# A change to a kernel

A Trainium2 kernel in raw Bass. Each change is traced through the code before it is run; then its result is given, and at the end why.

## The inputs

From the reference program:

~~~python
D_MODEL = 1024
BATCH = 1
SEQ = 512
DEPTH = 2
GRID_W = 64
CTX_LEN = 256
N_EVEN = (DEPTH + 1) // 2
N_ODD = DEPTH // 2
EPS = 1e-6
ML_HEADS = 4
ML_DK = 64
ML_DV = 128
ML_CHUNK = 64
SC_WIDTH = D_MODEL // 2
CONV_K = 3
HYB_SIZES = (ML_HEADS * ML_DK, ML_HEADS * ML_DK, ML_HEADS * ML_DV, ML_HEADS * ML_DV, 4 * ML_HEADS, SC_WIDTH, SC_WIDTH, SC_WIDTH)
HYB_IN = sum(HYB_SIZES)
HYB_OUT = ML_HEADS * ML_DV + SC_WIDTH
ATT_HEADS = 16
KV_HEADS = 4
HEAD_DIM = 64
ATT_IN = (ATT_HEADS + 2 * KV_HEADS) * HEAD_DIM
Q_BLOCK = 128
ROPE_THETA = 10000.0
MLP_HIDDEN = 4 * D_MODEL
MEM_LEN = 256
ROPE_THETA_2 = 500000.0
MLA_HEADS = 8
MLA_NOPE = 64
MLA_ROPE = 32
MLA_V = 64
MLA_Q_LORA = 384
MLA_KV_LORA = 256
DIFF_HEADS = 8
DIFF_D = 64
DIFF_ROT = DIFF_D // 4
MEM_HEADS = 4
MEM_HD = 128
N_BRANCH = 3
D_FF = 4 * D_MODEL
DEEPNORM_ALPHA = (2 * DEPTH) ** 0.25
DEEPNORM_BETA = (8 * DEPTH) ** -0.25
LN_EPS = 1e-5
MLA_OUT = MLA_HEADS * MLA_V
DIFF_QK = DIFF_HEADS * 2 * DIFF_D
def setup_inputs(seed=0):
    out = dict(first_inputs(seed))
    for name, value in second_inputs(seed + 1).items():
        if name != "x":
            out[name + "_2"] = value
    return out
def setup_inputs(seed=0):
    import zlib
    import numpy as np
    out = dict(_drawn_inputs(seed))
    spreads = {}
    factors = {'mlstm_norm_g': 5.931,
     'q_norm_g': 8.0,
     'k_norm_g': 8.0,
     'b_gate_2': 8.0,
     'mla_q_norm_2': 8.0,
     'mla_kv_norm_2': 8.0,
     'mla_w_uq_2': 3.527,
     'diff_lambda_2': 5.394,
     'diff_subln_2': 8.0}
    for name, (base, spread) in spreads.items():
        noise = np.random.default_rng([zlib.crc32(name.encode()), seed]).standard_normal(out[name].shape)
        drawn = base * np.exp(spread * noise) if base else spread * noise
        out[name] = __import__('jax').numpy.asarray(drawn.astype(out[name].dtype))
    for name, factor in factors.items():
        out[name] = (out[name] * factor).astype(out[name].dtype)
    return out
~~~

## The kernel

This version passes the check below. Parts that the changes do not touch are left out, as marked.

~~~python
from contextlib import ExitStack, contextmanager
import concourse.bass as bass
from concourse import mybir
F32, F32R, I32 = mybir.dt.float32, mybir.dt.float32r, mybir.dt.int32
ACT, ALU, AXX, AXXY = mybir.ActivationFunctionType, mybir.AluOpType, mybir.AxisListType.X, mybir.AxisListType.XY
P = 128
D, KT = 1024, 8
CTX, SEQ = 256, 512
TOK = CTX + SEQ
HALF = TOK // 2
X0 = CTX
EPS, LN_EPS = 1e-6, 1e-5
# ... lines 13 to 20 left out
QUARTERS = 4
# ... lines 22 to 26 left out
class Count:
    def __init__(self, credit=0):
        self.base, self.k = credit, 0
    def next(self, n=1):
        self.k += n
        return self.base + self.k
# ... lines 33 to 37 left out
        self.scored, self.exps_done, self.maxima_ready, self.combined = Count(), Count(), Count(), Count()
        self.high_done, self.low_ready, self.raw_done, self.turned_ready = Count(), Count(), Count(), Count()
        self.operands_ready, self.values_ready = Count(), Count()
        self.output_done, self.roots_done, self.diag_ready, self.scaled = Count(), Count(), Count(), Count()
class Tiles:
    def __init__(self, done, entered, free=None):
        self.done, self.entered, self.free = done, entered, free
        self.at, self.count, self.uses = 0, Count(), [Count() for _ in range(4)]
# ... lines 46 to 49 left out
    def take(self, pe):
        b, uses = self.reserve()
        pe.wait_ge(self.free[b], uses)
        return b
    def look(self, eng):
        b = self.at % 4
        self.at += 1
        eng.wait_ge(self.done, self.count.next())
        return b
    def skip(self, n=1):
        self.at += n
        self.count.next(n)
@contextmanager
def repeat(eng, trips, tiles, n_tiles, counts=(), chain=None):
# ... lines 64 to 72 left out
    tiles.at = 0
# ... lines 74 to 85 left out
    tiles.at = 0
    for (c, s), (b, k) in zip(pairs, starts):
        c.base, c.k = b, k + trips * s
def build(nc, a, out, n_blocks, extra):
    with ExitStack() as ctx:
        def sb(name, shape, dt=F32):
            return ctx.enter_context(nc.sbuf_tensor(name, shape, dt))
        def sem(name):
            return ctx.enter_context(nc.semaphore(name))
        psum = ctx.enter_context(nc.psum_tensor("psum", [P, 8, 512], F32))
        X = sb("X", [P, KT, TOK])
        Hh, Hl = sb("Hh", [P, KT, TOK], F32R), sb("Hl", [P, KT, TOK], F32R)
        Gh, Gl = sb("Gh", [P, KT, TOK], F32R), sb("Gl", [P, KT, TOK], F32R)
        raw = sb("raw", [P, 2, WORDS])
        Wh, Wl = sb("Wh", [P, 2, WORDS], F32R), sb("Wl", [P, 2, WORDS], F32R)
        M = sb("M", [P, 4096])
# ... lines 102 to 107 left out
        S0, S1 = sb("S0", [P, 512]), sb("S1", [P, 512])
        tab = sb("tab", [P, 4 * SEQ])
        const = sb("const", [P, CONST_COLS])
        ident, ones, bones, rot0, rot1, rot2 = (const[:, i * P:(i + 1) * P] for i in range(6))
# ... lines 112 to 121 left out
        soft = sb("soft", [P, 12])
# ... lines 123 to 126 left out
        w_landed = [sem("w_landed0"), sem("w_landed1")]
        w_high, w_low = sem("w_high"), sem("w_low")
        tile_done = sem("tile_done")
        bank_free = [sem(f"bank_free{b}") for b in range(4)]
        acc_done, acc_free = sem("acc_done"), sem("acc_free")
        handed, hand_free = sem("handed"), sem("hand_free")
        v_chain, a_chain = sem("v_chain"), sem("a_chain")
        for_pe, for_act = sem("for_pe"), sem("for_act")
        consts_loaded = sem("consts_loaded")
        loaded, layer_loaded, stored = sem("loaded"), sem("layer_loaded"), sem("stored")
        masks_loaded = sem("masks_loaded")
        ada_landed = [sem(f"ada_landed{s}") for s in range(4)]
        stage_landed = [sem(f"stage_landed{s}") for s in range(ADA_SLOTS)]
        ada_used, ada_summed = sem("ada_used"), sem("ada_summed")
        x_final, loops_entered = sem("x_final"), sem("loops_entered")
        layer_used, rows_done, sines = sem("layer_used"), sem("rows_done"), sem("sines")
        scored, exps_done, maxima_ready, combined = sem("scored"), sem("exps_done"), sem("maxima_ready"), sem("combined")
        high_done, low_ready, raw_done, turned_ready = sem("high_done"), sem("low_ready"), sem("raw_done"), sem("turned_ready")
# ... lines 145 to 150 stand in the diff
        head_values_high, head_values_ready = sem("head_values_high"), sem("head_values_ready")
        head_high, head_summed = sem("head_high"), sem("head_summed")
        block = ctx.enter_context(nc.Block())
        ada_read = []
        started_at = {"first": [], "latent": []}
        names = dict(locals())
        pe_program(nc, block, names, n_blocks)
        @block.sync
        def _(sp):
            sp.dma_start(vec[:], a["vec"]).then_inc(consts_loaded, 16)
            sp.dma_start(const[:], a["const"]).then_inc(consts_loaded, 16)
            for n in range(ADA_FIRST):
                if n == 4:
                    for dst, src in ((X[:, :, 0:CTX], a["ctxT"].rearrange("(k p) t -> p k t", p=P)),
                                     (X[:, :, X0:TOK], a["xT"].rearrange("(k p) t -> p k t", p=P))):
# ... lines 166 to 190 left out
            for k in range(KT):
                sp.wait_ge(x_final, 3 * KT + k + 1)
                sp.dma_start(out[k * P:(k + 1) * P, :], X[:, k, X0:TOK]).then_inc(stored, 16)
# ... lines 194 to 197 left out
def pool_program(nc, block, v, n_blocks):
    raw, Wh, Wl, stage, soft = (v[n] for n in ("raw", "Wh", "Wl", "stage", "soft"))
    @block.gpsimd
    def _(pool):
        converted, shares = [0], Count()
# ... lines 203 to 207 left out
        def low_blocks(until):
            while converted[0] < until:
                n = converted[0]
                if n % 2 == 0 and until - n >= 4:
                    with pool.Fori(n // 2, until // 2) as i:
                        for s in range(2):
                            low_block(2 * i + s, s)
                    converted[0] = until // 2 * 2
                else:
# ... lines 217 to 229 stand in the diff
            s, j = n % 16 % 3, n % 2
            for c in range(2):
                e = stage[:, s, c * SEQ:(c + 1) * SEQ]
                pool.tensor_scalar(e, e, soft[:, 4 * j + 2 + c:4 * j + 3 + c], None, ALU.mult).then_inc(v["combined"], 1)
        low_blocks(n_blocks)
VEC, LVEC = {}, {}
# ... lines 236 to 239 left out
    at = 0
# ... lines 241 to 247 left out
        lo, hi = max(t0, p0), min(t0 + n, p0 + pn)
# ... lines 249 to 260 left out
def hybrid_scratch(v):
    M = v["M"]
    return [M[:, i * TOK:(i + 1) * TOK] for i in (1, 2, 3)] + [M[:, 3328:4096]]
def gate_rows(v, d):
    M = v["M"]
# ... lines 266 to 272 left out
def latent_scratch(v):
    M = v["M"]
    kv, kv_sq, q_sq = ([M[:, t * SEQ:(t + 1) * SEQ] for t in ts] for ts in ((0, 1), (2, 3), (4, 5, 6)))
    return kv, kv_sq, q_sq, M[:, 7 * SEQ:8 * SEQ], v["sc"][:, 48:52], v["sc"][:, 52:56]
def layer_norm_scratch(v):
    M, sc = v["M"], v["sc"]
    scaled = [M[:, i * SEQ:(i + 1) * SEQ] for i in range(KT)]
# ... lines 280 to 282 left out
def norm_scratch(v, at):
    M = v["M"]
# ... lines 285 to 293 left out
def act_program(nc, block, v, n_blocks, extra):
    X, M, hand, raw, Wh, psum, vec, lvec, sc, tab = (v[n] for n in ("X", "M", "hand", "raw", "Wh", "psum", "vec", "lvec", "sc", "tab"))
    S0, S1, D32 = v["S0"], v["S1"], v["D32"]
    handed, hand_free, a_chain, for_act = v["handed"], v["hand_free"], v["a_chain"], v["for_act"]
    @block.scalar
    def _(act):
        tiles = Tiles(v["tile_done"], v["loops_entered"])
# ... lines 301 to 303 left out
        def next_weights():
# ... lines 305 to 307 left out
            act.activation(Wh[:, s], raw[:, s], ACT.Copy).then_inc(v["w_high"], 1)
# ... lines 309 to 328 left out
        def head_begun():
            nonlocal point
            for j, (t0, n) in enumerate(ALL_SEGS):
                b = tiles.look(act)
                act.activation(v["Gh"][0:64, 7, t0:t0 + n], psum[0:64, b, 0:n], ACT.Copy, scale=0.125).then_inc(v["head_high"], 1)
                act.activation(v["Kh"][0:64, t0:t0 + n], psum[64:128, b, 0:n], ACT.Copy).then_inc(v["head_high"], 1)
# ... lines 335 to 369 left out
        def shifted_layer_norm(bcol, residual, followed=True):
# ... lines 371 to 374 left out
            for k in range(KT):
                act.wait_ge(for_act, wants.next())
                bias = v["lvec"][:, bcol + k:bcol + k + 1]
# ... lines 378 to 388 left out
        def shifted_rms(segs, layer, which, at=1024):
# ... lines 390 to 397 left out
            scaled = norm_scratch(v, at)
# ... lines 399 to 454 left out
        for tt in range(6):
# ... lines 456 to 479 left out
        for h in range(ML_HEADS):
# ... lines 481 to 486 left out
            for group, n in ((0, CTX), (1, SEQ)):
                tiles.skip(2)
                for step, (kt, dirs) in enumerate(ML_KEYS[group]):
                    act.wait_ge(for_act, wants.next())
                    for d in dirs:
                        lo, hi, dg = ml_range(group, kt, d)
                        S, j = (S0, 0) if d == "f" else (S1, 1)
                        bias = dict(bias=v["acol"][:, j, kt, h:h + 1])
# ... lines 495 to 528 left out
        diff_counts = DiffCounts()
# ... lines 530 to 546 left out
        act.sem_inc(v["exps_done"], 2)
# ... lines 548 to 552 left out
def second_act(act, v, tiles, used, used_centred, give, from_bank, loop, l, mlp, shifted_layer_norm, wants,
               next_weights, diff_counts):
    lvec, sc, psum = v["lvec"], v["sc"], v["psum"]
    def gate_from(b, i, m):
        at = LVEC["b_gate"] + i * KT + m
        from_bank(b, SEQ, ACT.Sigmoid, bias=lvec[:, at:at + 1])
    def gate(i, m):
        gate_from(used(), i, m)
    def high_sums(ms):
        act.wait_ge(v["for_act"], wants.next())
        for m in ms:
            act.activation(v["Gh"][:, m, X0:TOK], v["M"][:, m * SEQ:(m + 1) * SEQ], ACT.Copy).then_inc(v["high_done"], 1)
# ... lines 565 to 576 left out
    kv, kv_sq, q_sq, _, _, _ = latent_scratch(v)
    act.wait_ge(v["layer_loaded"], 64 + 16 * l)
    def latent_queries(t):
# ... lines 580 to 582 left out
        act.activation(q_sq[t], psum[:, b, :], ACT.Square).then_inc(v["handed"], 1)
# ... lines 584 to 590 left out
    from_bank(tiles.look(act), 4, ACT.Sqrt, scale=1.0 / 256, bias=sc[:, 60:61])
# ... lines 592 to 600 left out
    diff_act(act, v, tiles, next_weights, gate_from, diff_counts)
    branch(1, False, True)
    memory_act(act, v, tiles, next_weights, gate, diff_counts)
# ... lines 604 to 611 left out
def attention_views(v):
    flat = v["stage"].rearrange("p s c -> p (s c)")
    exps = [flat[:, 1536 * s:1536 * (s + 1)] for s in range(2)]
    k32, k2 = v["tab"][:, 0:TOK], v["tab"][:, TOK:2 * TOK]
    M = v["M"]
    q_raw, q_sq = ([M[:, (t + j) * SEQ:(t + j + 1) * SEQ] for j in range(2)] for t in (2, 4))
# ... lines 618 to 624 stand in the diff
def attention_act(act, v, tiles, next_weights, counts):
# ... lines 626 to 649 stand in the diff
            c = slice(j * HALF, (j + 1) * HALF)
            act.activation(k32[:, c], psum[:, b, 0:HALF], ACT.Copy)
            act.activation(k2[:, c], psum[:, b, 0:HALF], ACT.Square).then_inc(v["raw_done"], 1)
        next_weights()
    def queries(t):
        b = tiles.look(act)
        act.activation(q_raw[t], psum[:, b, :], ACT.Copy, scale=vec[:, VEC["qg"]:VEC["qg"] + 1])
        act.activation(q_sq[t], psum[:, b, :], ACT.Square).then_inc(v["raw_done"], 1)
        next_weights()
    def values():
        for j in range(2):
            b = tiles.look(act)
            act.activation(v_raw[:, j * HALF:(j + 1) * HALF], psum[:, b, 0:HALF], ACT.Copy).then_inc(v["raw_done"], 1)
        next_weights()
    def root(n):
        b = tiles.look(act)
        act.activation(roots[:, 0:n], psum[:, b, 0:n], ACT.Sqrt, scale=1.0 / 64, bias=v["sc"][:, 60:61]).then_inc(v["roots_done"], 1)
    def high_keys():
        act.activation(Kh[:], k32, ACT.Copy).then_inc(v["high_done"], 1)
    def high_queries(t):
        act.activation(Qh[:], q_raw[t], ACT.Copy).then_inc(v["high_done"], 1)
    def high_values():
        for c, n in ((0, 4), (4, 2)):
            b = tiles.look(act)
            act.activation(Vh[:, c:c + n, :], psum[:, b, 0:n * P].rearrange("p (k d) -> p k d", d=P), ACT.Copy).then_inc(v["high_done"], 1)
# ... lines 675 to 726 left out
def latent_act(act, v, tiles, from_bank, next_weights, gate_from, gate, counts):
    psum, X, stage, soft, S0 = (v[n] for n in ("psum", "X", "stage", "soft", "S0"))
    root_q = latent_scratch(v)[4]
    Hh, Gh, Kh, Qh, Vh = (v[n] for n in ("Hh", "Gh", "Kh", "Qh", "Vh"))
    def exps(n):
# ... lines 732 to 736 left out
        last.then_inc(v["exps_done"], 1)
    def raw_queries():
        b = tiles.look(act)
        act.activation(S0[0:96, :], psum[0:96, b, :], ACT.Copy, scale=96 ** -0.5).then_inc(v["raw_done"], 1)
    def keys_and_raw_values(head):
        b = tiles.look(act)
        r = 4 + 2 * (head % 2)
        act.activation(Kh[0:64, 0:SEQ], psum[0:64, b, :], ACT.Copy).then_inc(v["high_done"], 1)
        act.activation(X[:, r:r + 2, 0:CTX], psum[:, b, :].rearrange("p (a t) -> p a t", t=CTX), ACT.Copy).then_inc(v["raw_done"], 1)
    def high_queries():
        act.wait_ge(v["turned_ready"], counts.turned_ready.next())
        act.activation(Qh[0:96, :], S0[0:96, :], ACT.Copy).then_inc(v["high_done"], 1)
    def high_values():
        b = tiles.look(act)
        act.activation(Vh[:, 0:4, :], psum[:, b, :].rearrange("p (a d) -> p a d", d=P), ACT.Copy).then_inc(v["high_done"], 1)
    def high_weights(qt):
        b = tiles.look(act)
        act.activation(Hh[:, qt // 2:KT:2, qt % 2 * P:(qt % 2 + 1) * P], psum[:, b, :].rearrange("p (a q) -> p a q", q=P),
                       ACT.Copy).then_inc(v["high_done"], 1)
    def high_output(head):
        b = tiles.look(act)
        rows = slice(64 * (head % 2), 64 * (head % 2) + 64)
        act.activation(Gh[rows, head // 2, X0:TOK], psum[64:128, b, :], ACT.Copy).then_inc(v["high_done"], 1)
# ... lines 760 to 764 left out
    def high_twin(c):
        act.wait_ge(v["turned_ready"], counts.turned_ready.next())
        act.activation((Qh[:], Kh[:, 0:SEQ])[c].rearrange("p (a t) -> p a t", t=CTX), X[:, 2 * c:2 * c + 2, 0:CTX],
                       ACT.Copy).then_inc(v["high_done"], 1)
    take_twin(0, 64 ** -0.5)
    raw_queries()
    from_bank(tiles.look(act), 4, ACT.Sqrt, scale=1.0 / 384, bias=v["sc"][:, 60:61])
# ... lines 772 to 777 left out
        more, before = h < 7, h > 0
# ... lines 779 to 803 left out
def diff_act(act, v, tiles, next_weights, gate_from, counts):
    psum, X, stage, soft, S0, S1 = (v[n] for n in ("psum", "X", "stage", "soft", "S0", "S1"))
    Hh, Gh, Kh, Qh, Vh = (v[n] for n in ("Hh", "Gh", "Kh", "Qh", "Vh"))
    def halves(x):
        return x.rearrange("p (a t) -> p a t", t=CTX)
    def exps(n):
        s, j = n % 3, n % 2
        act.wait_ge(v["maxima_ready"], counts.maxima_ready.next())
        for c in range(2):
            last = act.activation(stage[:, s, c * SEQ:(c + 1) * SEQ], psum[:, 4 + 2 * j + c, :], ACT.Exp,
                                  bias=soft[:, 4 * j + c:4 * j + c + 1], accum_out=soft[:, 4 * j + 2 + c:4 * j + 3 + c])
# ... lines 815 to 835 left out
    def output():
        b = tiles.look(act)
        act.activation(S0[:], psum[:, b, :], ACT.Copy)
        act.activation(S1[:], psum[:, b, :], ACT.Square).then_inc(v["output_done"], 1)
# ... lines 840 to 846 left out
        more, before = h < 7, h > 0
# ... lines 848 to 890 left out
def memory_act(act, v, tiles, next_weights, gate, counts):
    psum, X, stage, soft, sc = (v[n] for n in ("psum", "X", "stage", "soft", "sc"))
    Hh, Gh, Kh, Qh, Vh = (v[n] for n in ("Hh", "Gh", "Kh", "Qh", "Vh"))
    def exps(h):
        for i in range(2):
            act.wait_ge(v["maxima_ready"], counts.maxima_ready.next())
            for a in range(2):
                c, q = 4 * (h % 2) + 2 * i + a, 2 * i + a
                last = act.activation(stage[:, h % 3, q * CTX:(q + 1) * CTX], psum[:, 4 + 2 * (h % 2) + i, a * CTX:(a + 1) * CTX], ACT.Exp,
                                      bias=soft[:, c:c + 1], accum_out=sc[:, 20 + c:21 + c])
        last.then_inc(v["exps_done"], 1)
    def high(dst, src):
        act.activation(dst, src, ACT.Copy).then_inc(v["high_done"], 1)
# ... lines 904 to 941 left out
def pe_program(nc, block, v, n_blocks):
    Hh, Hl, Gh, Gl, Wh, Wl = (v[n] for n in ("Hh", "Hl", "Gh", "Gl", "Wh", "Wl"))
    Ph, Pl, Qh, Ql, Kh, Kl, Vh, Vl = (v[n] for n in ("Ph", "Pl", "Qh", "Ql", "Kh", "Kl", "Vh", "Vl"))
    psum, S0, S1, M, tab, diag, onesr = (v[n] for n in ("psum", "S0", "S1", "M", "tab", "diag", "onesr"))
    ones, bones, ident, rot0, rot1, rot2 = (v[n] for n in ("ones", "bones", "ident", "rot0", "rot1", "rot2"))
    @block.tensor
    def _(pe):
        tiles = Tiles(v["tile_done"], v["loops_entered"], v["bank_free"])
        n_block, low, ready, acc = [0], Count(2 * QUARTERS), Count(), Count()
        repeated = [0]
        def blocks_started():
            return n_block[0] + repeated[0]
# ... lines 954 to 983 left out
            mm.then_inc(v["tile_done"], 1)
        def project_block(act, segs, per_k=None, ks=range(KT)):
# ... lines 986 to 988 left out
        def project_first(*segs_of):
# ... lines 990 to 1000 left out
                            mm.then_inc(v["tile_done"], 1)
        def exact(dst_rows, n, lhsT, rhs):
            b = tiles.take(pe)
            pe.matmul(psum[0:dst_rows, b, 0:n], lhsT, rhs, start=True, stop=True).then_inc(v["tile_done"], 1)
# ... lines 1005 to 1022 left out
                column_sums(tiles.take(pe), 0, S0).then_inc(v["tile_done"], 1)
# ... lines 1024 to 1034 left out
            column_sums(b, 12, last_squares(v)).then_inc(v["tile_done"], 1)
# ... lines 1036 to 1050 left out
            mm.then_inc(v["tile_done"], 1)
# ... lines 1052 to 1065 left out
                        mm.then_inc(v["tile_done"], 1)
# ... lines 1067 to 1090 left out
        def ada_products(q):
            b = tiles.take(pe)
            for j in range(2):
# ... lines 1094 to 1103 left out
                for k in range(KT):
                    rows = slice(32 * (k % 4), 32 * (k % 4) + 32)
# ... lines 1106 to 1110 left out
                    mm.then_inc(v["tile_done"], 1)
# ... lines 1112 to 1118 left out
            mm.then_inc(v["tile_done"], 1)
# ... lines 1120 to 1142 left out
                    mm.then_inc(v["tile_done"], 1)
# ... lines 1144 to 1168 left out
        for h in range(ML_HEADS):
# ... lines 1170 to 1184 left out
                        head_spread(tiles.take(pe), j, v["tile_done"])
# ... lines 1186 to 1189 left out
                head_sums(tiles.take(pe), v["tile_done"])
# ... lines 1191 to 1197 left out
            for group, g0, n in ((0, 0, CTX), (1, X0, SEQ)):
# ... lines 1199 to 1203 left out
                def values(kt, d, count):
# ... lines 1205 to 1211 left out
                    c, first, last = slice(lo, hi), d not in started, count
# ... lines 1213 to 1223 left out
                            True, True).then_inc(v["tile_done"], 1)
# ... lines 1225 to 1241 left out
                mm.then_inc(v["tile_done"], 1)
# ... lines 1243 to 1254 left out
        for part in parts:
            output_part((3,), *part)
        ada(point)
        for m in range(2, KT):
            project_block(G, ALL_SEGS)
        rms_stats(ALL_SEGS)
# ... lines 1261 to 1267 stand in the diff
        rms_stats(X_SEGS)
        mlp(X_SEGS)
        for l in range(2):
            _, kv_sq, q_sq, kv_diag, _, _ = latent_scratch(v)
            def square_sums(squares):
                wait_ready()
                column_sums(tiles.take(pe), 0, squares).then_inc(v["tile_done"], 1)
            if l == 0:
                project_first(X_SEGS)
                project_block(H, X_SEGS)
            else:
                project_first(X_SEGS, X_SEGS)
            project_block(H, X_SEGS)
            square_sums(kv_sq[0])
            project_block(H, X_SEGS)
            wait_ready()
            exact(96, SEQ, rot1[0:96, 0:96], S0[0:96, :])
# ... lines 1285 to 1288 left out
            exact(P, 2, ones[0:64, :], v["sc"][0:64, 16:18])
            project_block(H, X_SEGS)
            project_block(H, X_SEGS)
            wait_ready()
            cq = [tuple(g[:, 4 + t, X0:TOK] for g in G) for t in range(3)]
            latent_pe(pe, v, tiles, weights, project_block, mm3, exact, cq, n_block, lambda: square_sums(q_sq[0]), diff_counts, blocks_started)
            tools = tiles, weights, project, project_block, wait_ready, mm3, psum, v["tile_done"]
            branch(pe, tools, H, G, True, lambda: None)
            last_spread = diff_pe(pe, v, tiles, weights, project_block, mm3, exact, diff_counts)
            branch(pe, tools, H, G, False, last_spread)
            memory_pe(pe, v, tiles, project_block, mm3, diff_counts)
            branch(pe, tools, H, G, True, lambda: None)
            for m in range(KT):
                project_block(G, X_SEGS, per_k=1 if m == 0 else 0, ks=OUT_ORDER)
                centre(m)
# ... lines 1304 to 1318 stand in the diff
            pe.wait_ge(v["operands_ready"], counts.operands_ready.next())
        for c in range(2):
            k = slice(c * HALF, (c + 1) * HALF)
            for i, (x, y) in enumerate(((Qh, Kh), (Qh, Kl), (Ql, Kh))):
                for a in range(2):
                    rows = slice(64 * a, 64 * a + 64)
                    mm = pe.matmul(psum[:, 4 + 2 * a + c, 0:HALF], x[rows, q], y[rows, k], start=i == 0, stop=i == 2)
                    if i == 2:
                        mm.then_inc(v["scored"], 1)
# ... lines 1328 to 1342 stand in the diff
        dst = psum[:, b, :].rearrange("p (a q) -> p a q", a=2)
        for kt in range(6):
            w = [g[:, 2 * kt:2 * kt + 2, 0:CTX] if kt < 4 else p[:, kt - 4, :].rearrange("p (a q) -> p a q", a=2)
                 for g, p in zip(G, (Ph, Pl))]
            mm = mm3(dst, (Vh[:, kt, :], Vl[:, kt, :]), w, kt == 0, kt == 5)
        mm.then_inc(v["tile_done"], 1)
    def keys():
        project_block(H, ALL_SEGS)
    def queries():
        project_block(H, X_SEGS)
# ... lines 1353 to 1355 left out
        at = 0
# ... lines 1357 to 1363 left out
        mm.then_inc(v["tile_done"], 1)
# ... lines 1365 to 1369 left out
    def rotated_keys():
        pe.wait_ge(v["keys_scaled"], keys_scaled.next())
# ... lines 1372 to 1374 left out
    def turned_values():
        pe.wait_ge(v["raw_done"], counts.raw_done.next(2))
        for c, n in ((0, 4), (4, 2)):
            b = tiles.take(pe)
            for i in range(n):
                mm = pe.transpose(psum[:, b, i * P:(i + 1) * P], v_raw[:, (c + i) * P:(c + i + 1) * P], ident)
            mm.then_inc(v["tile_done"], 1)
    project_first(ALL_SEGS, X_SEGS)
# ... lines 1383 to 1388 left out
    square_sums(1)
    turned_values()
    for g in range(4):
        more = g < 3
        for u in range(8):
# ... lines 1394 to 1402 stand in the diff
                rotated_queries(1)
                if more:
                    keys()
            if u == 1 and g == 2:
                turned_values()
            if more:
# ... lines 1409 to 1414 left out
                    queries()
                if u == 5:
                    rotated_keys()
                if u == 6:
                    rotated_queries(0)
# ... lines 1420 to 1428 stand in the diff
    Ph, Pl, Wh, Wl = (v[n] for n in ("Ph", "Pl", "Wh", "Wl"))
    def scores(n):
        j = n % 2
        v["started_at"]["latent"].append(blocks_started())
        pe.wait_ge(v["exps_done"], counts.exps_done.next())
        for c in range(2):
            q = slice((2 * j + c) * P, (2 * j + c + 1) * P)
            mm3(psum[:, 4 + 2 * j + c, :], (Qh[0:96, q], Ql[0:96, q]), (Kh[0:96, 0:SEQ], Kl[0:96, 0:SEQ]),
                True, True).then_inc(v["scored"], 1)
    def queries():
# ... lines 1439 to 1442 left out
        for k in range(3):
            mm = mm3(psum[0:96, b, :], (uq[0][:, k], uq[1][:, k]), cq[k], k == 0, k == 2)
        mm.then_inc(v["tile_done"], 1)
# ... lines 1446 to 1454 left out
        mm.then_inc(v["tile_done"], 1)
    def turned_values(head):
        b = tiles.take(pe)
        for tt in range(4):
            mm = pe.transpose(psum[:, b, tt * P:(tt + 1) * P], X[:, 4 + 2 * (head % 2) + tt // 2, tt % 2 * P:(tt % 2 + 1) * P], ident)
        mm.then_inc(v["tile_done"], 1)
    def turned_weights(n):
        for c in range(2):
            b = tiles.take(pe)
            pe.wait_ge(v["combined"], counts.combined.next())
# ... lines 1465 to 1467 left out
            mm.then_inc(v["tile_done"], 1)
    def output():
        b = tiles.take(pe)
        pe.wait_ge(v["values_ready"], counts.values_ready.next())
        pe.wait_ge(v["low_ready"], counts.low_ready.next())
        dst = psum[:, b, :].rearrange("p (a t) -> p a t", a=2)
        for kt in range(4):
            mm = mm3(dst, (Vh[:, kt, :], Vl[:, kt, :]), tuple(x[:, 2 * kt:2 * kt + 2, 0:CTX] for x in (Hh, Hl)), kt == 0, kt == 3)
        mm.then_inc(v["tile_done"], 1)
# ... lines 1477 to 1486 left out
        more, before = h < 7, h > 0
# ... lines 1488 to 1511 left out
def diff_pe(pe, v, tiles, weights, project_block, mm3, exact, counts):
    psum, X, stage, S1, diag = (v[n] for n in ("psum", "X", "stage", "S1", "diag"))
    Hh, Hl, Qh, Ql, Kh, Kl, Vh, Vl = (v[n] for n in ("Hh", "Hl", "Qh", "Ql", "Kh", "Kl", "Vh", "Vl"))
    ones, ident, rot2 = v["ones"], v["ident"], v["rot2"]
    def scores(n):
        j, q = n % 2, slice(n % 4 * P, (n % 4 + 1) * P)
        pe.wait_ge(v["exps_done"], counts.exps_done.next())
        for i, (x, y) in enumerate(((Qh, Kh), (Qh, Kl), (Ql, Kh))):
            for c in range(2):
                rows = slice(64 * c, 64 * c + 64)
# ... lines 1522 to 1524 left out
    def turned_weights(n, b=None):
        b = tiles.take(pe) if b is None else b
        pe.wait_ge(v["combined"], counts.combined.next())
        for kt in range(4):
            mm = pe.transpose(psum[:, b, kt * P:(kt + 1) * P], stage[:, n % 3, kt * P:(kt + 1) * P], ident)
        mm.then_inc(v["tile_done"], 1)
# ... lines 1531 to 1536 left out
        for tt in range(4):
            mm = pe.transpose(psum[:, b, tt * P:(tt + 1) * P], X[:, 6 + tt // 2, tt % 2 * P:(tt % 2 + 1) * P], ident)
        mm.then_inc(v["tile_done"], 1)
    def output():
        b = tiles.take(pe)
        pe.wait_ge(v["values_ready"], counts.values_ready.next())
        pe.wait_ge(v["low_ready"], counts.low_ready.next())
        dst = psum[:, b, :].rearrange("p (a t) -> p a t", a=2)
        for kt in range(4):
            mm = mm3(dst, (Vh[:, kt, :], Vl[:, kt, :]), tuple(x[:, 2 * kt:2 * kt + 2, 0:CTX] for x in (Hh, Hl)), kt == 0, kt == 3)
        mm.then_inc(v["tile_done"], 1)
# ... lines 1548 to 1552 left out
        mm.then_inc(v["tile_done"], 1)
# ... lines 1554 to 1567 left out
        mm.then_inc(v["tile_done"], 1)
# ... lines 1569 to 1573 left out
        for tt in range(2):
            mm = pe.transpose(psum[:, b, tt * P:(tt + 1) * P], X[:, 6, tt * P:(tt + 1) * P], ident)
        mm.then_inc(v["tile_done"], 1)
# ... lines 1577 to 1580 left out
            pe.matmul(psum[:, b, :], ones, diag[:].rearrange("p b q -> p (b q)"), start=True, stop=True).then_inc(v["tile_done"], 1)
        return issue
    for h in range(8):
        more, before = h < 7, h > 0
# ... lines 1585 to 1613 left out
def memory_pe(pe, v, tiles, project_block, mm3, counts):
    psum, X, stage, ident = (v[n] for n in ("psum", "X", "stage", "ident"))
# ... lines 1616 to 1633 left out
            mm.then_inc(v["tile_done"], 1)
    def output(h):
        b = tiles.take(pe)
        pe.wait_ge(v["values_ready"], counts.values_ready.next())
        pe.wait_ge(v["low_ready"], counts.low_ready.next())
        dst = psum[:, b, :].rearrange("p (a t) -> p a t", a=2)
        for kt in range(2):
            at = 4 * (h % 2) + 2 * kt
            mm = mm3(dst, (Vh[:, kt, :], Vl[:, kt, :]), tuple(x[:, at:at + 2, 0:CTX] for x in H), kt == 0, kt == 1)
        mm.then_inc(v["tile_done"], 1)
# ... lines 1644 to 1646 left out
        for tt in range(2):
            mm = pe.transpose(psum[:, b, tt * P:(tt + 1) * P], X[:, 6, tt * P:(tt + 1) * P], ident)
        mm.then_inc(v["tile_done"], 1)
# ... lines 1650 to 1666 left out
def branch(pe, tools, H, G, paired, between=None):
    tiles, weights, project, project_block, wait_ready, mm3, psum, tile_done = tools
    for m in range(0, KT, 2):
# ... lines 1670 to 1675 left out
        if begun:
# ... lines 1677 to 1679 left out
            def half(w, j):
# ... lines 1681 to 1702 left out
def dve_program(nc, block, v, a, out):
    X, M, tab, hand, psum, S0, S1 = (v[n] for n in ("X", "M", "tab", "hand", "psum", "S0", "S1"))
    Hh, Hl, Gh, Gl, Kh, Kl, Qh, Ql, Vh, Vl, Ph, Pl = (v[n] for n in ("Hh", "Hl", "Gh", "Gl", "Kh", "Kl", "Qh", "Ql", "Vh", "Vl", "Ph", "Pl"))
    vec, lvec, mod, sc, ident, ones, diag, acol = (v[n] for n in ("vec", "lvec", "mod", "sc", "ident", "ones", "diag", "acol"))
# ... lines 1707 to 1709 left out
    def _(dve):
        tiles = Tiles(v["tile_done"], v["loops_entered"])
# ... lines 1712 to 1714 left out
        def do(ins):
            ins.then_inc(chain_sem, 1)
            dve.wait_ge(chain_sem, chain.next())
        def tt(dst, x, y, op):
            do(dve.tensor_tensor(dst, x, y, op))
# ... lines 1720 to 1731 left out
        def take(n, p=slice(0, P)):
            dve.wait_ge(v["handed"], took.next())
            s = slot[0] % 2
            slot[0] += 1
            return hand[p, s, 0:n]
        def give_back():
            dve.sem_inc(v["hand_free"], 1)
        def look():
            b = tiles.look(dve)
            return b
        def free(b):
            dve.sem_inc(v["bank_free"][b], 1)
        def tt_last(b, dst, x, y, op):
            dve.tensor_tensor(dst, x, y, op).then_inc(v["bank_free"][b], 1)
# ... lines 1746 to 1768 left out
        def rms(segs, layer, which, at=1024):
# ... lines 1770 to 1785 left out
            for k in range(KT + 1):
                if k < KT:
                    for lo, hi, c in parts:
                        if k == 0:
                            dve.wait_ge(v["spread_done"], spread.next())
                        last = dve.scalar_tensor_tensor(out=T[k % 3][:, lo:hi], in0=X[:, k, lo:hi], scalar=A[:, 8 * c + k:8 * c + k + 1],
                                                        in1=psum[:, 5 - c, 0:hi - lo], op0=ALU.mult, op1=ALU.mult)
                    last.then_inc(v["for_act"], 1)
                if k > 0:
                    dve.wait_ge(v["handed"], took.next())
                    for lo, hi, c in parts:
                        last = dve.scalar_tensor_tensor(out=Hl[:, k - 1, lo:hi], in0=T[(k - 1) % 3][:, lo:hi],
# ... lines 1798 to 1838 left out
        def layer_norm(gcol, bcol, residual, followed=True):
# ... lines 1840 to 1857 left out
            for k in range(KT + followed):
# ... lines 1859 to 1867 left out
                if k > 0 and followed:
                    dve.wait_ge(v["handed"], took.next())
                    last = dve.scalar_tensor_tensor(out=Hl[:, k - 1, X0:TOK], in0=T[(k - 1) % 4], scalar=lvec[:, bcol + k - 1:bcol + k],
# ... lines 1871 to 1876 left out
        def add_gated(m, segs, part, followed=False):
            for t0, n in segs:
                b = look()
                if part is None:
                    last = dve.scalar_tensor_tensor(out=X[:, m, t0:t0 + n], in0=X[:, m, t0:t0 + n], scalar=1.0, in1=psum[:, b, 0:n],
                                                    op0=ALU.mult, op1=ALU.add)
                else:
                    for lo, hi, c in parts_of(t0, n):
                        last = dve.scalar_tensor_tensor(out=X[:, m, lo:hi], in0=psum[:, b, lo - t0:hi - t0], scalar=mod[:, part, m, c:c + 1],
# ... lines 1886 to 2178 left out
        diff_counts = DiffCounts()
# ... lines 2180 to 2232 left out
        for l in range(2):
            dve.wait_ge(v["layer_loaded"], 64 + 16 * l)
            kv, kv_sq, q_sq, kv_diag, root_q, root_kv = latent_scratch(v)
# ... lines 2236 to 2266 left out
            dve.tensor_tensor(kv_diag.rearrange("p (b q) -> p b q", q=P), ident.unsqueeze(1).broadcast_to([P, 4, P]),
                              root_kv.unsqueeze(2).broadcast_to([P, 4, P]), ALU.mult).then_inc(v["for_pe"], 1)
# ... lines 2269 to 2298 left out
            def low_sums(ms):
                for m in ms:
                    dve.wait_ge(v["high_done"], diff_counts.high_done.next())
# ... lines 2302 to 2335 left out
            for m in range(KT):
                b = look()
                stt(X[:, m, X0:TOK], X[:, m, X0:TOK], ALPHA, psum[:, b, :], ALU.mult, ALU.add)
# ... lines 2339 to 2344 left out
                centred_sums(m)
            layer_norm(LVEC["ln2_g"], LVEC["ln2_b"], False, followed=l == 0)
            dve.sem_inc(v["layer_used"], 1)
def attention_dve(dve, v, look, free, do, tt, tt_last, ts, stt, counts):
    psum, vec, S0, ident, M = (v[n] for n in ("psum", "vec", "S0", "ident", "M"))
# ... lines 2350 to 2355 stand in the diff
        for a in range(2):
            dve.wait_ge(v["scored"], counts.scored.next(3 if a == 0 else 1))
            do(dve.tensor_reduce(neg[:, a:a + 1], psum[:, 4 + 2 * a:6 + 2 * a, 0:HALF], AXXY, ALU.max, negate=True))
            dve.tensor_tensor(bias[:, a:a + 1], neg[:, a:a + 1], root_q[g % 2][t][:, 2 * qt + a:2 * qt + a + 1],
# ... lines 2360 to 2366 stand in the diff
        for i in range(3):
            b = look()
            high()
            low, bank = key_rows(Gl, Pl, i, u % 4), psum[:, b, :].rearrange("p (k q) -> p k q", q=P)
            if i < 2:
                tt_last(b, low, bank, key_rows(Gh, Ph, i, u % 4).bitcast(F32), ALU.subtract)
            else:
# ... lines 2374 to 2391 stand in the diff
            dve.wait_ge(v["raw_done"], counts.raw_done.next())
            free(b)
    def inverse_roots(g, t):
        b = look()
        dve.wait_ge(v["roots_done"], counts.roots_done.next())
        free(b)
        n = 14 if t == 0 else 8
        do(dve.reciprocal(roots[:, 0:n], roots[:, 0:n]))
        ts(root_q[g % 2][t], roots[:, n - 8:n], 64 ** -0.5, ALU.mult)
        if t == 0:
            dve.tensor_tensor(diag, ident.unsqueeze(1).broadcast_to([P, 6, P]), roots[:, 0:6].unsqueeze(2).broadcast_to([P, 6, P]),
                              ALU.mult).then_inc(v["diag_ready"], 1)
    def scale_keys():
        for j in range(2):
            b = look()
            k = k32[:, j * HALF:(j + 1) * HALF]
            stt(k, k, vec[:, VEC["kg"]:VEC["kg"] + 1], psum[:, b, 0:HALF], ALU.mult, ALU.mult)
            free(b)
        dve.sem_inc(v["keys_scaled"], 1)
# ... lines 2411 to 2418 left out
    def low_queries(t):
        high()
        dve.tensor_tensor(Ql[:], q_raw[t], Qh[:].bitcast(F32), ALU.subtract).then_inc(v["operands_ready"], 1)
# ... lines 2422 to 2441 left out
    for g in range(4):
        more = g < 3
        for u in range(8):
# ... lines 2445 to 2447 left out
            combine(u)
            if u == 3:
                low_queries(1)
            if u == 7 and more:
                low_keys()
# ... lines 2453 to 2460 stand in the diff
                turn(q_raw[1])
                if more:
                    raw_taken(2)
            if u == 1 and g == 2:
                low_values()
            if more:
# ... lines 2467 to 2473 left out
                if u == 5:
                    turn(k32[:, X0:TOK])
                if u == 6:
                    turn(q_raw[0])
                    inverse_roots(g + 1, 1)
# ... lines 2479 to 2484 stand in the diff
    Hh, Hl, Gh, Gl, Kh, Kl, Qh, Ql, Vh, Vl = (v[n] for n in ("Hh", "Hl", "Gh", "Gl", "Kh", "Kl", "Qh", "Ql", "Vh", "Vl"))
    X = v["X"]
    sinM, cosM, sinD, cosD = tables
    def maxima(n):
        j = n % 2
        dve.wait_ge(v["scored"], counts.scored.next(2))
        largest = soft[:, 4 * j:4 * j + 2]
        do(dve.tensor_reduce(largest, psum[:, 4 + 2 * j:6 + 2 * j, :], AXX, ALU.max, negate=True))
        dve.tensor_tensor(largest, largest, root_q[:, 2 * j:2 * j + 2], ALU.mult).then_inc(v["maxima_ready"], 1)
    def divide(n):
        s, j = n % 3, n % 2
        dve.wait_ge(v["exps_done"], counts.exps_done.next())
        over = soft[:, 4 * j + 2:4 * j + 4]
        dve.reciprocal(over, over).then_inc(v["shares_ready"], 1)
    def high():
        dve.wait_ge(v["high_done"], counts.high_done.next())
# ... lines 2501 to 2515 left out
    def low_keys(first=False):
# ... lines 2517 to 2537 left out
        at = (slice(None), slice(qt // 2, KT, 2), slice(qt % 2 * P, (qt % 2 + 1) * P))
# ... lines 2539 to 2543 left out
    def low_output(head):
        b = look()
        high()
        rows = slice(64 * (head % 2), 64 * (head % 2) + 64)
# ... lines 2548 to 2563 left out
        hi, lo = (x.rearrange("p (a t) -> p a t", t=CTX) for x in ((Qh[:], Ql[:]), (Kh[:, 0:SEQ], Kl[:, 0:SEQ]))[c])
# ... lines 2565 to 2580 left out
        more, before = h < 7, h > 0
# ... lines 2582 to 2610 left out
def diff_dve(dve, v, look, free, do, tt, tt_last, ts, stt, tables, neg_lam, gain, gate, for_pe, counts):
    psum, X, stage, soft, S0, ident = (v[n] for n in ("psum", "X", "stage", "soft", "S0", "ident"))
    Hh, Hl, Gh, Gl, Kh, Kl, Qh, Ql, Vh, Vl = (v[n] for n in ("Hh", "Hl", "Gh", "Gl", "Kh", "Kl", "Qh", "Ql", "Vh", "Vl"))
# ... lines 2614 to 2623 left out
    def combine(n):
# ... lines 2625 to 2629 left out
        first, second = stage[:, s, 0:SEQ], stage[:, s, SEQ:2 * SEQ]
# ... lines 2631 to 2633 left out
    def high():
        dve.wait_ge(v["high_done"], counts.high_done.next())
    def low_weights(qt, b):
        high()
        at = (slice(None), slice(qt // 2, KT, 2), slice(qt % 2 * P, (qt % 2 + 1) * P))
# ... lines 2639 to 2656 left out
        hi, lo = ((Qh[:], Ql[:]), (Kh[:, 0:SEQ], Kl[:, 0:SEQ]))[c]
# ... lines 2658 to 2678 left out
        dve.sem_inc(v["scaled"], 1)
# ... lines 2680 to 2684 left out
    for h in range(8):
        more, before = h < 7, h > 0
# ... lines 2687 to 2726 left out
        else:
            low_memory()
            operands_complete()
            first = gate()
# ... lines 2731 to 2743 left out
def memory_dve(dve, v, look, free, do, tt, ts, stt, gate, for_pe, counts):
    psum, stage, soft, sc = (v[n] for n in ("psum", "stage", "soft", "sc"))
    Hh, Hl, Gh, Gl, Kh, Kl, Qh, Ql, Vh, Vl = (v[n] for n in ("Hh", "Hl", "Gh", "Gl", "Kh", "Kl", "Qh", "Ql", "Vh", "Vl"))
# ... lines 2747 to 2758 left out
            dve.tensor_scalar(e, e, over[:, q:q + 1], None, ALU.mult).then_inc(v["combined"], 1)
    def low(dst, src, hi):
# ... lines 2761 to 2783 left out
        at = slice(4 * (h % 2) + i, 4 * (h % 2) + 4, 2)
# ... lines 2785 to 2818 left out
    def block(m, cols, rows=slice(None), width=P):
# ... lines 2820 to 2880 left out
        first = branch(0, slice(0, 512), True)
# ... lines 2882 to 2979 left out
~~~

## The check

Each version is built for the chip and then run in the instruction-level simulator with its race detector on. The run must end, and the outputs must be finite and agree with the reference within bounds. A version can fail by a data race, a semaphore race, a deadlock, NaN or inf, wrong values, a read of memory that it has not written, or a refusal by the build. The simulator fills memory that was never written with NaN and refuses most reads of bytes that still belong to an earlier tile. The race detector takes semaphore waits and drains, with what follows from them, as order. Queue order serves between TensorE's matmuls and transposes, except in the row-tile case below; on another engine it does not order a compute instruction's write after an earlier compute instruction's read, whatever the distance. It also counts as data races, when nothing orders them, two engines on one PSUM bank and 32-partition quadrant, reads included; two matmuls from different row tiles of one tiling mode into one bank and quadrant; and two Pool instructions in which different Q7 cores both read or both write the same 16 partitions, the cores being counted from each operand's start partition. A wait on an engine's compute instruction covers its earlier compute instructions. Most reads of SBUF or PSUM bytes last written under another tensor's name are refused, padding included.

## Change 1, to the kernel above

~~~diff
--- before.py
+++ after.py
@@ -145,6 +145,7 @@
         operands_ready, values_ready = sem("operands_ready"), sem("values_ready")
         output_done, roots_done, diag_ready, scaled = sem("output_done"), sem("roots_done"), sem("diag_ready"), sem("scaled")
         keys_scaled = sem("keys_scaled")
+        sums_inverted, outputs_scaled = sem("sums_inverted"), sem("outputs_scaled")
         shares_ready = sem("shares_ready")
         spread_done, squared = sem("spread_done"), sem("squared")
         value_block_done, head_values_done = sem("value_block_done"), sem("head_values_done")
@@ -217,13 +218,6 @@
                     low_block(n, n % 2)
                     converted[0] += 1
         pool.sem_inc(v["w_low"], 2 * QUARTERS)
-        exp, total = attention_views(v)[0], attention_views(v)[8]
-        for u, started in enumerate(v["started_at"]["first"]):
-            low_blocks(started + 2)
-            pool.wait_ge(v["shares_ready"], shares.next())
-            for a in range(2):
-                e = exp[u % 2][:, TOK * a:TOK * (a + 1)]
-                pool.tensor_scalar(e, e, total[u % 2][:, a:a + 1], None, ALU.mult).then_inc(v["combined"], 1)
         for n, started in enumerate(v["started_at"]["latent"]):
             low_blocks(started + 2)
             pool.wait_ge(v["shares_ready"], shares.next())
@@ -618,7 +612,7 @@
     v_raw = M[:, 6 * SEQ:6 * SEQ + TOK]
     soft = v["ada_sum"][:, 0, :]
     root_q = [[soft[:, 20 + 16 * p + 8 * t:28 + 16 * p + 8 * t] for t in range(2)] for p in range(2)]
-    return exps, k32, k2, q_raw, q_sq, v_raw, soft[:, 12:14], soft[:, 14:16], (soft[:, 16:18], soft[:, 66:68]), soft[:, 52:66], root_q
+    return exps, k32, k2, q_raw, q_sq, v_raw, soft[:, 12:14], soft[:, 14:16], [soft[:, 68 + 2 * s:70 + 2 * s] for s in range(4)], soft[:, 52:66], root_q
 def key_rows(wide, narrow, i, qt):
     q = slice(qt % 2 * P, (qt % 2 + 1) * P)
     return wide[:, 4 * i:4 * i + 4, q] if i < 2 else narrow[:].rearrange("p k (a q) -> p (k a) q", a=2)[:, :, q]
@@ -626,24 +620,23 @@
     psum, vec = v["psum"], v["vec"]
     Gh, Ph, Kh, Qh, Vh = (v[n] for n in ("Gh", "Ph", "Kh", "Qh", "Vh"))
     exp, k32, k2, q_raw, q_sq, v_raw, neg, bias, total, roots, root_q = attention_views(v)
+    scaled = Count()
     def exps(g, u):
         t, qt = u // 4, u % 4
         for a in range(2):
             act.wait_ge(v["maxima_ready"], counts.maxima_ready.next())
             e = exp[u % 2][:, TOK * a:TOK * (a + 1)].rearrange("p (c k) -> p c k", c=2)
             act.activation(e, psum[:, 4 + 2 * a:6 + 2 * a, 0:HALF], ACT.Exp, scale=root_q[g % 2][t][:, 2 * qt + a:2 * qt + a + 1],
-                           bias=bias[:, a:a + 1], accum_out=total[u % 2][:, a:a + 1]).then_inc(v["exps_done"], 1)
+                           bias=bias[:, a:a + 1], accum_out=total[u % 4][:, a:a + 1]).then_inc(v["exps_done"], 1)
     def high_weights(u):
         for i in range(3):
             b = tiles.look(act)
             act.activation(key_rows(Gh, Ph, i, u % 4), psum[:, b, :].rearrange("p (k q) -> p k q", q=P),
                            ACT.Copy).then_inc(v["high_done"], 1)
     def high_output(g, t, half):
-        b = tiles.look(act)
-        mine, q = slice(64 * (g % 2), 64 * (g % 2) + 64), slice(X0 + 256 * half, X0 + 256 * half + 256)
-        for a in range(2):
-            act.activation(Gh[64 * a:64 * a + 64, 2 * g + t, q], psum[mine, b, 256 * a:256 * a + 256],
-                           ACT.Copy).then_inc(v["high_done"], 1)
+        tiles.skip()
+        act.wait_ge(v["outputs_scaled"], scaled.next())
+        act.activation(Gh[:, 2 * g + t, X0 + 256 * half:X0 + 256 * half + 256], v["S1"][:, 0:256], ACT.Copy).then_inc(v["high_done"], 1)
     def keys():
         for j in range(2):
             b = tiles.look(act)
@@ -1261,7 +1254,7 @@
         mlp(ALL_SEGS)
         rms_stats(ALL_SEGS)
         diff_counts = DiffCounts()
-        attention_pe(pe, v, tiles, project_block, project_first, mm3, exact, diff_counts, blocks_started)
+        attention_pe(pe, v, tiles, project_block, project_first, mm3, exact, diff_counts)
         wait_ready()
         for m in range(KT):
             project_block(G, X_SEGS)
@@ -1304,15 +1297,15 @@
             layer_stats()
             mlp(X_SEGS, centre)
             layer_stats()
-def attention_pe(pe, v, tiles, project_block, project_first, mm3, exact, counts, blocks_started):
+def attention_pe(pe, v, tiles, project_block, project_first, mm3, exact, counts):
     psum, hand, ident, ones, bones, rot0 = (v[n] for n in ("psum", "hand", "ident", "ones", "bones", "rot0"))
     H, G, Ph, Pl = (v["Hh"], v["Hl"]), (v["Gh"], v["Gl"]), v["Ph"], v["Pl"]
     Qh, Ql, Kh, Kl, Vh, Vl = (v[n] for n in ("Qh", "Ql", "Kh", "Kl", "Vh", "Vl"))
     exp, k32, k2, q_raw, q_sq, v_raw = attention_views(v)[:6]
-    keys_scaled = Count()
+    total = attention_views(v)[8]
+    keys_scaled, inverted, scaled = Count(), Count(), Count()
     def scores(g, u):
         q = slice(u % 4 * P, (u % 4 + 1) * P)
-        v["started_at"]["first"].append(blocks_started())
         if g or u:
             pe.wait_ge(v["exps_done"], counts.exps_done.next(2))
         if u % 4 == 0:
@@ -1328,15 +1321,23 @@
     def turned_weights(u):
         for i in range(3):
             b = tiles.take(pe)
-            if i == 0:
-                pe.wait_ge(v["combined"], counts.combined.next(2))
             for k in range(2):
                 for a in range(2):
                     at = TOK * a + (2 * i + k) * P
                     mm = pe.transpose(psum[:, b, (2 * k + a) * P:(2 * k + a + 1) * P], exp[u % 2][:, at:at + P], ident)
             mm.then_inc(v["tile_done"], 1)
-    def output(first_of_values):
+    def spread_sums(pair):
+        pe.wait_ge(v["sums_inverted"], inverted.next(2))
+        if scaled.k:
+            pe.wait_ge(v["outputs_scaled"], scaled.k)
+        scaled.next()
+        for a in range(2):
+            for j in range(2):
+                pe.matmul(psum[:, 4 + 2 * a + j, HALF:SEQ], total[2 * (pair % 2) + j][:, a:a + 1].broadcast_to([P, P]), ident,
+                          start=True, stop=True)
+    def output(pair, first_of_values):
         b = tiles.take(pe)
+        spread_sums(pair)
         pe.wait_ge(v["low_ready"], counts.low_ready.next(2))
         if first_of_values:
             pe.wait_ge(v["values_ready"], counts.values_ready.next())
@@ -1394,9 +1395,9 @@
             scores(g, u)
             if u % 2:
                 if u > 1:
-                    output(u == 3 and g % 2 == 0)
+                    output((u - 3) // 2, u == 3 and g % 2 == 0)
                 elif g > 0:
-                    output(False)
+                    output(3, False)
             if g or u:
                 turned_weights(u - 1)
             if u == 0:
@@ -1420,9 +1421,9 @@
                     square_sums(1)
                     if g == 1:
                         keys()
-    counts.exps_done.next(2)
+    pe.wait_ge(v["exps_done"], counts.exps_done.next(2))
     turned_weights(7)
-    output(False)
+    output(3, False)
 def latent_pe(pe, v, tiles, weights, project_block, mm3, exact, cq, n_block, query_sums, counts, blocks_started):
     psum, X, stage, S0, ident, rot1 = (v[n] for n in ("psum", "X", "stage", "S0", "ident", "rot1"))
     Hh, Hl, Qh, Ql, Kh, Kl, Vh, Vl = (v[n] for n in ("Hh", "Hl", "Qh", "Ql", "Kh", "Kl", "Vh", "Vl"))
@@ -2350,6 +2351,7 @@
     Gh, Gl, Ph, Pl, Kh, Kl, Qh, Ql, Vh, Vl = (v[n] for n in ("Gh", "Gl", "Ph", "Pl", "Kh", "Kl", "Qh", "Ql", "Vh", "Vl"))
     exp, k32, k2, q_raw, q_sq, v_raw, neg, bias, total, roots, root_q = attention_views(v)
     cosA, sinA = M[:, 0:SEQ], M[:, SEQ:2 * SEQ]
+    scaled = Count()
     diag = v["hand"][:].rearrange("p s c -> p (s c)")[:, 0:TOK].rearrange("p (b q) -> p b q", q=P)
     def maxima(g, u):
         t, qt = u // 4, u % 4
@@ -2360,7 +2362,7 @@
                               ALU.mult).then_inc(v["maxima_ready"], 1)
     def combine(u):
         dve.wait_ge(v["exps_done"], counts.exps_done.next(2))
-        dve.reciprocal(total[u % 2], total[u % 2]).then_inc(v["shares_ready"], 1)
+        dve.reciprocal(total[u % 4], total[u % 4]).then_inc(v["sums_inverted"], 1)
     def high(n=1):
         dve.wait_ge(v["high_done"], counts.high_done.next(n))
     def low_weights(u):
@@ -2374,18 +2376,20 @@
                 tt(low, bank, key_rows(Gh, Ph, i, u % 4).bitcast(F32), ALU.subtract)
         free(b)
         dve.sem_inc(v["low_ready"], 1)
+    def scaled_output(g):
+        b = look()
+        mine = slice(64 * (g % 2), 64 * (g % 2) + 64)
+        for a in range(2):
+            out = dve.tensor_tensor(v["S1"][64 * a:64 * a + 64, 0:256].rearrange("p (j q) -> p j q", q=P),
+                                    psum[mine, b, 256 * a:256 * a + 256].rearrange("p (j q) -> p j q", q=P),
+                                    psum[mine, 4 + 2 * a:6 + 2 * a, HALF:SEQ], ALU.mult)
+        out.then_inc(v["outputs_scaled"], 1)
+        dve.wait_ge(v["outputs_scaled"], scaled.next())
+        free(b)
     def low_output(g, t, half):
-        b = look()
-        mine, q = slice(64 * (g % 2), 64 * (g % 2) + 64), slice(X0 + 256 * half, X0 + 256 * half + 256)
-        high(2)
-        rows = slice(0, 64), slice(64, P)
-        dve.tensor_tensor(Gl[rows[0], 2 * g + t, q], psum[mine, b, 0:256], Gh[rows[0], 2 * g + t, q].bitcast(F32), ALU.subtract)
-        low, bank, hi = Gl[rows[1], 2 * g + t, q], psum[mine, b, 256:512], Gh[rows[1], 2 * g + t, q].bitcast(F32)
-        if (g, t, half) == (3, 1, 1):
-            tt(low, bank, hi, ALU.subtract)
-            free(b)
-        else:
-            tt_last(b, low, bank, hi, ALU.subtract)
+        q = slice(X0 + 256 * half, X0 + 256 * half + 256)
+        high()
+        do(dve.tensor_tensor(Gl[:, 2 * g + t, q], v["S1"][:, 0:256], Gh[:, 2 * g + t, q].bitcast(F32), ALU.subtract))
     def raw_taken(n=1):
         for _ in range(n):
             b = look()
@@ -2453,8 +2457,10 @@
                 low_queries(0)
             if u % 2:
                 if u > 1:
+                    scaled_output(g)
                     low_output(g, (u - 3) // 4, (u - 3) // 2 % 2)
                 elif g > 0:
+                    scaled_output(g - 1)
                     low_output(g - 1, 1, 1)
                 low_weights(u - 1)
             if u == 0:
@@ -2479,6 +2485,7 @@
                     if g == 1:
                         raw_taken(2)
     low_weights(7)
+    scaled_output(3)
     low_output(3, 1, 1)
 def latent_dve(dve, v, look, free, do, tt, tt_last, ts, tables, root_q, query_roots, gate, for_pe, counts):
     psum, stage, soft, S0, S1 = (v[n] for n in ("psum", "stage", "soft", "S0", "S1"))
~~~

### Trace

1. The hunks, in order.
- New semaphores `sums_inverted` and `outputs_scaled`.
- The pool program loses its first-attention loop: waits on `shares_ready`, products into `exp`, increments of `combined`.
- `total` grows from two pairs of columns to four, `soft[:, 68:76]`.
- ACT `exps` accumulates into `total[u % 4]`. `high_output` skips its tile, waits on `outputs_scaled` and copies `S1[:, 0:256]` to `Gh`.
- PE drops `blocks_started` and the `combined` wait. It adds `spread_sums`, four matmuls into banks 4 to 7, columns `HALF:SEQ`. `output` takes a pair number. The last `exps_done.next(2)` becomes a real wait.
- DVE `combine` increments `sums_inverted`. `scaled_output` multiplies the output bank by the spread sums into `S1`. `low_output` subtracts `Gh` from `S1`.

2. Do the removed waits stay balanced? Pool no longer waits on `shares_ready` for the 32 first-attention steps, and DVE no longer increments it there. Pool no longer increments `combined` there, and PE no longer takes `combined.next(2)`. Both pairs leave together, so the later Pool counter, which starts from zero, matches the `divide` increments. The leftover `low_blocks` work is still driven by the latent list and the final `low_blocks(n_blocks)`. The latent list keeps its absolute `blocks_started()` values, so the conversions for the first attention now run in the plain low-block sequence. No imbalance appears there.

3. Is `exp` now read by PE before ACT has written it? At step u, `scores(g, u)` waits `exps_done.next(2)`, which covers both halves of step u-1. `turned_weights(u - 1)` comes afterwards. For the last block, `pe.wait_ge(v["exps_done"], counts.exps_done.next(2))` covers u = 7. Every transpose has its producer behind a wait.

4. Is `total` overwritten too soon? Slot u % 4 is rewritten at u+4. For pair 0 (slots 0 and 1), PE reads at u = 3. ACT writes slot 0 again at u = 4, after `scored` of `scores(4)`. PE issued `scores(4)` after the spread matmuls, and MATMULs complete in program order, so a wait on those scores covers the earlier reads. DVE's reciprocal is followed by `sums_inverted`, which PE awaits before it reads. Pair indices: u = 3, 5, 7 give 0, 1, 2, and u = 1 of the next group gives 3, so `pair % 2` picks slots 0-1, 2-3, 0-1, 2-3. These match. Columns 68:76 overlap neither roots at 52:66 nor `root_q` at 20:52. Other users of 68:76 during this phase are not printed.

5. Are the spread matmul operands legal? The stationary operand is F32 `[P, 1]` broadcast to `[P, P]`, and `ident` is F32 and moves 128 columns. The product is total[q] at every output row, in column q. The output is 128 columns, 384 to 511, inside one 2 KiB bank. `start=True` clears bits for the whole bank, but the scores group there has already stopped. The arithmetic is as intended.

6. Who else uses banks 4 to 7 when `spread_sums` writes them? Take g = 0, u = 3. PE runs `scores(0, 3)`, which waits for the exps of u = 2, writes `psum[:, 4 + 2 * a + c, 0:HALF]`, and increments `scored`. The next statement is `output(0, True)`: `tiles.take(pe)`, then `sums_inverted` at least 2, then no `outputs_scaled` wait because `scaled.k` is 0, then the four matmuls into banks 4, 5, 6 and 7, all 128 partitions.
Meanwhile DVE's `maxima(0, 3)` reads `psum[:, 4 + 2 * a:6 + 2 * a, 0:HALF]` after `scored`, and ACT's `exps(0, 3)` reads the same banks after `maxima_ready`. The columns are disjoint (0:384 against 384:512), but the bank and all four quadrants are the same. The Trainium skill's PSUM page says that disjoint columns of one bank still collide and that a guard must be by bank and quadrant.

7. Does any wait close that? `sums_inverted` at 2 is reached by `combine(0)` and `combine(1)`, both before `maxima(0, 3)` in DVE order. The `exps_done` wait in `scores(0, 3)` covers u = 2 only. The wait on `low_ready` stands after `spread_sums(pair)` in `output`. The remaining candidate is `tiles.take`, which needs the bank's use four tiles ago freed. The tile just before is that of `queries()` and the three before it are those of `turned_weights(1)`, so the one needed is the first of these three. DVE takes tiles in order. Some of its loop lines are left out, but even a free after the maxima would not cover ACT's `exps(0, 3)`, unless it followed `combine(3)`. The first DVE statement printed after `combine(3)` that frees a tile is in `scaled_output`, for this very output tile; an older free there would have to come from projections, and none is printed. The conflict is unordered.

8. A middle trip: g = 1, u = 5. The `sums_inverted` threshold is 8 + 4 = 12, which is `combine(3)` of that group. The `outputs_scaled` wait is for the previous output, at step 3. Neither covers `maxima(1, 5)` or `exps(1, 5)`. In the last call, after the u = 7 exps wait, ACT and DVE have finished reading scores, so that one trip is clean. Fifteen of the sixteen outputs have the conflict.

9. Is the reader side also exposed? `scaled_output` reads banks 4 to 7 columns `HALF:SEQ` at step 3. At g = 3, PE's `scores(3, 4)` waits `exps_done` for u = 3, which ACT gives before DVE's `combine(3)` and `scaled_output`. In this last group, where PE takes no tile on the output's own bank before those scores, PE may therefore write scores into bank 4 while DVE reads the spread. `outputs_scaled` is awaited only at step 5. That is a second unordered pair in the same banks, in the last group.

10. Is the multiply itself allowed? Both tensor inputs, `psum[mine, b, ...]` and `psum[mine, 4 + 2 * a:6 + 2 * a, HALF:SEQ]`, lie in PSUM. The Trainium skill says VectorE takes at most one tensor input from PSUM, and that a second reads as zeros with no error reported. This is a hardware-rule fault that a builder check may refuse, or that would leave wrong values; the skill names no refusal for it.

11. Is `S1` handed over safely? DVE signals `outputs_scaled`, ACT copies and raises `high_done`, DVE waits on `high()` and subtracts through `do`, which waits for completion. The next write of `S1` follows both reads. The first DVE half is covered by the increment on the second. This closes.

12. Weighing: the bank conflict of steps 6 and 7 rests on printed waits and recurs in nearly every output, with step 9 beside it. The two-PSUM-input multiply could stop the version earlier only if the builder checks for it, and otherwise shows later as values. The forecast is a data race on PSUM banks 4 to 7, between the spread matmuls and the readers of the scores.

Verdict before the run: it fails with a data race (chance of passing: 4 in 100).

### Result

The version was refused by the build.

~~~text
AssertionError: tensor_tensor: in0 and in1 cannot both be in PSUM; an instruction reads at most one non-scalar input from PSUM (copy one to SBUF first)
  line 1710, in dve_program: @block.vector
  line 2181, in _: attention_dve(dve, v, look, free, do, tt, tt_last, ts, stt, diff_counts)
  line 2460, in attention_dve: scaled_output(g)
  line 2383, in scaled_output: out = dve.tensor_tensor(v["S1"][64 * a:64 * a + 64, 0:256].rearrange("p (j q) -> p j q", q=P),
~~~

## Trying a fix

Step 10 found this: line 2383, inside `scaled_output`, gives `tensor_tensor` both the output bank and the spread banks. One factor must pass through SBUF. The bank conflict of steps 6 to 8 also holds, so the spread gets a ring tile of its own, outside banks 4 to 7.

~~~diff
--- before.py
+++ after.py
@@ -635,5 +635,5 @@
                            ACT.Copy).then_inc(v["high_done"], 1)
     def high_output(g, t, half):
-        tiles.skip()
+        tiles.skip(2)
         act.wait_ge(v["outputs_scaled"], scaled.next())
         act.activation(Gh[:, 2 * g + t, X0 + 256 * half:X0 + 256 * half + 256], v["S1"][:, 0:256], ACT.Copy).then_inc(v["high_done"], 1)
@@ -1304,5 +1304,5 @@
     exp, k32, k2, q_raw, q_sq, v_raw = attention_views(v)[:6]
     total = attention_views(v)[8]
-    keys_scaled, inverted, scaled = Count(), Count(), Count()
+    keys_scaled, inverted = Count(), Count()
     def scores(g, u):
         q = slice(u % 4 * P, (u % 4 + 1) * P)
@@ -1328,15 +1328,15 @@
             mm.then_inc(v["tile_done"], 1)
     def spread_sums(pair):
+        b = tiles.take(pe)
         pe.wait_ge(v["sums_inverted"], inverted.next(2))
-        if scaled.k:
-            pe.wait_ge(v["outputs_scaled"], scaled.k)
-        scaled.next()
         for a in range(2):
             for j in range(2):
-                pe.matmul(psum[:, 4 + 2 * a + j, HALF:SEQ], total[2 * (pair % 2) + j][:, a:a + 1].broadcast_to([P, P]), ident,
-                          start=True, stop=True)
+                at = (2 * a + j) * P
+                mm = pe.matmul(psum[:, b, at:at + P], total[2 * (pair % 2) + j][:, a:a + 1].broadcast_to([P, P]), ident,
+                               start=True, stop=True)
+        mm.then_inc(v["tile_done"], 1)
     def output(pair, first_of_values):
+        spread_sums(pair)
         b = tiles.take(pe)
-        spread_sums(pair)
         pe.wait_ge(v["low_ready"], counts.low_ready.next(2))
         if first_of_values:
@@ -2379,9 +2379,13 @@
     def scaled_output(g):
         b = look()
+        for a in range(2):
+            rows = slice(64 * a, 64 * a + 64)
+            do(dve.tensor_copy(v["S1"][rows, 256:512], psum[rows, b, 256 * a:256 * a + 256]))
+        free(b)
+        b = look()
         mine = slice(64 * (g % 2), 64 * (g % 2) + 64)
         for a in range(2):
-            out = dve.tensor_tensor(v["S1"][64 * a:64 * a + 64, 0:256].rearrange("p (j q) -> p j q", q=P),
-                                    psum[mine, b, 256 * a:256 * a + 256].rearrange("p (j q) -> p j q", q=P),
-                                    psum[mine, 4 + 2 * a:6 + 2 * a, HALF:SEQ], ALU.mult)
+            rows = slice(64 * a, 64 * a + 64)
+            out = dve.tensor_tensor(v["S1"][rows, 0:256], psum[mine, b, 256 * a:256 * a + 256], v["S1"][rows, 256:512], ALU.mult)
         out.then_inc(v["outputs_scaled"], 1)
         dve.wait_ge(v["outputs_scaled"], scaled.next())
~~~

Each product now has one PSUM input, and `tile_done` and `bank_free` guard the spread's bank, so banks 4 to 7 hold scores alone. Each output takes two tiles on all three engines; 16 extra tiles keep the ring's alignment by four. The risks are a deadlock through the tighter ring, another user of `S1[:, 256:512]` or of the sums' columns, and left-out counts. The printed order speaks against a deadlock, so passing is likelier than not. Chance of passing: 72 in 100.

The patched version passed the check.

The pass confirms that the two-tile counts, the ring and `S1[:, 256:512]` hold in the simulator; the patched version was not run on a chip. The forecast's case against a deadlock leaned partly on left-out lines. The patch cures the fault for the check. It adds two copies per output on DVE, each waited for, though the first wait adds order that the disjoint rows do not need. No run tested the move off banks 4 to 7 alone.

## Why change 1 failed

The rule is a limit on operands: a VectorE instruction takes at most one tensor input from PSUM. The builder states it in its message, and the Trainium skill's PSUM page gives it too. Before the change, Pool scaled the weights in SBUF ahead of the transposes, so no product of two PSUM operands was needed, and `low_output` subtracted an SBUF `Gh` from its one PSUM input.

On a chip. The build refuses this version, so no program exists and nothing reaches a chip.

The trace in hindsight. Step 10 reached the deciding line, quoting both `psum` operands and the one-input limit, but left the outcome as something that "a builder check may refuse". Step 12 then ranked it below the bank conflict of steps 6 to 9: it allowed that a builder check would stop the version earlier, yet it forecast the data race, and that verdict was wrong.

The ordering was available before the run. The operand pair is fixed in the code and illegal on all sixteen outputs whatever the schedule. The check builds the kernel before the race detector sees it, and a refusal by the build is one of its listed failures. A fault of that kind comes ahead of a race, which can be met only in a program that was built.

The counts in step 8 hold: the sixth output waits for `sums_inverted` at 12, and fifteen of the sixteen outputs have the claimed overlap. That conflict was never run, and the patched version does not have it, because its spread no longer writes banks 4 to 7.

To carry over. When a change gives a VectorE instruction two tensor inputs, check that at most one of them lies in PSUM, whichever engine wrote them; a pointer scalar does not count. Rank such an operand fault, which the build can meet, ahead of any race that needs a built program.
